# A change to a kernel

A Trainium2 kernel in raw Bass. Each change is traced through the code before it is run; then its result is given, and at the end why.

## The inputs

From the reference program:

~~~python
D_MODEL = 2048
BATCH = 1
SEQ = 256
DEPTH = 2
GRID_W = 64
HEAD_DIM = 128
A_HEADS = 8
A_KV_HEADS = 2
B_HEADS = 4
B_Q_LORA = 512
B_KV_LORA = 256
B_NOPE = 128
B_ROPE = 64
B_V = 128
C_HEADS = 4
WIN_ROWS = 8
WIN_COLS = 16
D_MIX = A_HEADS * HEAD_DIM + B_HEADS * B_V + C_HEADS * HEAD_DIM
Q_BLOCK = 128
ROPE_THETA = 10000.0
NORM_EPS = 1e-6
IN_SPLITS = (
    A_HEADS * HEAD_DIM,
    A_KV_HEADS * HEAD_DIM,
    A_KV_HEADS * HEAD_DIM,
    A_HEADS * HEAD_DIM,
    B_Q_LORA,
    B_KV_LORA,
    B_ROPE,
    B_HEADS * B_V,
    C_HEADS * HEAD_DIM,
    C_HEADS * HEAD_DIM,
    C_HEADS * HEAD_DIM,
    C_HEADS * HEAD_DIM,
)
D_IN = sum(IN_SPLITS)
DEPTH_2 = 1
MIX_WIDTH = D_MODEL
NSA_HEAD_DIM = 64
NSA_HEADS = (MIX_WIDTH // 2) // NSA_HEAD_DIM
NSA_KV_HEADS = max(1, NSA_HEADS // 4)
NSA_GROUP = NSA_HEADS // NSA_KV_HEADS
NSA_WIDTH = NSA_HEADS * NSA_HEAD_DIM
NSA_KV_WIDTH = NSA_KV_HEADS * NSA_HEAD_DIM
CMP_LEN = 32
CMP_STRIDE = 16
CMP_HIDDEN = 128
EPS = 1e-6
def setup_inputs(seed=0):
    out = dict(first_inputs(seed))
    for name, value in second_inputs(seed + 1).items():
        if name != "x":
            out[name + "_2"] = value
    return out
def setup_inputs(seed=0):
    import zlib
    import numpy as np
    out = dict(_drawn_inputs(seed))
    spreads = {}
    factors = {'b_q_norm': 2.673,
     'b_ada_2': 7.85,
     'g_norm_mix_2': 8.0,
     'g_norm_ffn_2': 26.553,
     'g_norm_final_2': 8.058,
     'cmp_pe_k_2': 8.0,
     'cmp_pe_v_2': 43.693,
     'cmp_k_w1_2': 3.299,
     'cmp_k_w2_2': 3.147,
     'g_nsa_out_2': 64.0,
     'g_ret_out_2': 8.0,
     'peer_u_2': 2.669}
    for name, (base, spread) in spreads.items():
        noise = np.random.default_rng([zlib.crc32(name.encode()), seed]).standard_normal(out[name].shape)
        drawn = base * np.exp(spread * noise) if base else spread * noise
        out[name] = __import__('jax').numpy.asarray(drawn.astype(out[name].dtype))
    for name, factor in factors.items():
        out[name] = (out[name] * factor).astype(out[name].dtype)
    return out
~~~

## The kernel

This version passes the check below. Parts that the changes do not touch are left out, as marked.

~~~python
from contextlib import ExitStack
import numpy as np
import concourse.bass as bass
from concourse import mybir
P = 128
F32 = mybir.dt.float32
F32R = mybir.dt.float32r
F16 = mybir.dt.float16
U32 = mybir.dt.uint32
ALU = mybir.AluOpType
ACT = mybir.ActivationFunctionType
AX = mybir.AxisListType.X
SEQ, DM = 256, 2048
T = SEQ // P
KD = DM // P
LAYERS = 2
# ... lines 17 to 20 left out
NSA_HEADS, NSA_D = 16, 64
# ... lines 22 to 27 left out
R = 4
UNIT = 2048
# ... lines 30 to 37 left out
G_EXP = G_WQ + WQ_G
PARTS = 4
PART = KEYS // PARTS
PART_G = PART // R
EXPERT_ORDER = ("U0", "U1", "V0", "U2", "V1", "U3", "V2", "V3")
G_OF = {name: G_EXP + i * PART_G for i, name in enumerate(EXPERT_ORDER)}
HALVED = "V2"
PASS_G = PART_G // 2
# ... lines 46 to 102 left out
class Steps:
    def __init__(self, eng, sem):
        self.eng, self.sem, self.base, self.n = eng, sem, 0, 0
    def region(self, base):
        self.base, self.n = base, 0
    def __call__(self, ins):
        ins.then_inc(self.sem, 1)
        self.n += 1
    def done(self):
        self.eng.wait_ge(self.sem, self.base + self.n)
# ... lines 113 to 120 left out
def block(nc, stream, ada, cond, small, const1, const2, decays, keys, nbr_bias, g_post, g_final, x, out):
    ctx = ExitStack()
    def sb(name, shape, dt=F32):
        return ctx.enter_context(nc.sbuf_tensor(name, shape, dt))
    def sem(name):
        return ctx.enter_context(nc.semaphore(name))
    with ctx:
        X = sb("X", [P, T, DM])
        ring = sb("ring", [P, R, UNIT])
# ... lines 130 to 137 left out
        pairs = []
        with ExitStack() as before_stage:
            pairs.append(before_stage.enter_context(nc.sbuf_tensor("pairs0", [P, 2, 2, SEQ], F32R)))
        stage_h, stage_l = sb("stage_h", [P, 2, SEQ], F32R), sb("stage_l", [P, 2, SEQ], F32R)
# ... lines 142 to 149 left out
        with ExitStack() as before_hh:
            pairs.append(before_hh.enter_context(nc.sbuf_tensor("pairs1", [P, 2, 2, SEQ], F32R)))
        hhl = sb("hhl", [P, KD, 2, SEQ], F32R)
        hh, hl = hhl[:, :, 0, :], hhl[:, :, 1, :]
        wh, wl = sb("wh", [P, 2, UNIT], F32R), sb("wl", [P, 2, UNIT], F32R)
        act_e = [sb("act0", [P, PART, SEQ]), sb("act1", [P, PART, SEQ])]
        ps = ctx.enter_context(nc.psum_tensor("ps", [P, 8, 512], F32))
# ... lines 157 to 190 left out
        gpost = area(ACTS + 6144 + KD * SEQ, DM)
# ... lines 192 to 204 left out
        decay3 = [area(256 + DM, 4, 3 * P), area(WL + 1536, 4, 3 * P)]
# ... lines 206 to 209 left out
        cmp_in = [area(256 + DM, 4, CMP_LEN, NCMP), area(HH + 4096, 4, CMP_LEN, NCMP)]
# ... lines 211 to 218 left out
        flat = [act_e[i][:, :, :].rearrange("p a b -> p (a b)") for i in range(2)]
# ... lines 220 to 238 left out
        gate2row = side
        gfin = area(0, DM, buf=flat[0])
        ysum = [area(4096, T, DM, buf=flat[i]) for i in range(2)]
        ysum2 = area(HH + KD * SEQ, T, DM // 2)
        squares = area(0, T, DM, buf=flat[1])
# ... lines 244 to 255 left out
        grow = area(ACTS + 6144 + KD * SEQ, DM)
# ... lines 257 to 265 left out
        x_done, x_half, xg_done, grow_done = sem("x_done"), sem("x_half"), sem("xg_done"), sem("grow_done")
# ... lines 267 to 291 left out
        rss_done, rrs_done, r_normed = sem("rss_done"), sem("rrs_done"), sem("r_normed")
        r_ready = sem("r_ready")
        nss_done, nrs_done, n_normed, ot_full, ot_done = (sem("nss_done"), sem("nrs_done"), sem("n_normed"),
                                                          sem("ot_full"), sem("ot_done"))
        g1_full = sem("g1_full")
        sc_full, sc_done, sc_done2, routed, rexp_in, rexp_done = sem("sc_full"), sem("sc_done"), sem("sc_done2"), sem("routed"), sem("rexp_in"), sem("rexp_done")
# ... lines 298 to 309 stand in the diff
        TM_N = TM_G + WO_G
        N_TM2 = LAYERS * TM_N
        N_WO2 = N_TM2 + TM2_G
        N_FM = LAYERS * FM_G * R
        N_WQ = N_FM + FM2_G * R
        N_U = N_WQ + WQ_G * R
# ... lines 316 to 318 left out
        def _(sp):
            sp.dma_start(ring[:, 0, :], stream[0]).then_inc(w_ready[0], 16)
            sp.dma_start(SM[:, :], small).then_inc(loaded, 16)
            sp.dma_start(X[:, :, :], x.rearrange("b (t p) d -> p (b t) d", p=P)).then_inc(loaded, 16)
            sp.dma_start(crow, cond.rearrange("p (a b) -> p a b", a=2)).then_inc(cond_ready, 16)
            for s in range(1, R):
                sp.dma_start(ring[:, s, :], stream[s]).then_inc(w_ready[s], 16)
            with sp.Fori(1, GROUPS) as g:
                for s in range(R):
                    sp.wait_ge(lo_done, g * R + (s + 1 - R))
                    sp.dma_start(ring[:, s, :], stream[g * R + s]).then_inc(w_ready[s], 16)
            sp.wait_ge(unit_done, G_OF["V3"] * R)
            sp.dma_start(gfin, g_final).then_inc(gfin_ready, 16)
            for t in range(T):
                sp.wait_ge(fin_ready, t + 1)
                sp.dma_start(out[0, t * P:(t + 1) * P, :], X[:, t, :]).then_inc(out_done, 16)
            sp.wait_ge(out_done, 16 * T)
        @blk.tensor
        def _(pe):
# ... lines 338 to 345 left out
            def split(g, c):
                pe.wait_ge(lo_done, g * R + (c + 1))
# ... lines 348 to 353 left out
            def rows_group(g, n, pair, cols=512, use=None, layer=None, after_first=None, place=(0, 1, 2, 3)):
                pe.wait_ge(tm_free, n + 1)
                for s in range(R):
                    if use is not None:
                        operand_part(use, s)
                    if layer is not None:
                        norm_part(layer, s)
                    split(g, s)
                    for t in range(T):
                        tok = slice(t * P, (t + 1) * P)
                        for kk in range(4):
                            w, k = slice(kk * 512, kk * 512 + cols), 4 * place[s] + kk
                            first, end = s == 0 and kk == 0, s == R - 1 and kk == 3
                            o = ps[:, 2 * pair + t, 0:cols]
                            mm(o, hh[:, k, tok], wh[:, s % 2, w], start=first, stop=False)
                            mm(o, hh[:, k, tok], wl[:, s % 2, w], start=False, stop=False)
                            last = mm(o, hl[:, k, tok], wh[:, s % 2, w], start=False, stop=end)
                    last.then_inc(unit_done, 1)
                    if after_first is not None and s == 0:
                        after_first()
            def up(g, c, n, use=None, halves=None):
                pe.wait_ge(fm_free, n + 1)
                if halves is None:
                    split(g, c)
                else:
                    pe.wait_ge(lo_half, halves)
                for k in range(KD):
                    if halves is not None and k == KD // 2:
                        split(g, c)
                        settle()
                    if use is not None and k % 4 == 0:
                        operand_part(use, k // 4)
                    w = slice(k * P, (k + 1) * P)
                    mm(ps[:, 4 + c, :], wh[:, c % 2, w], hhl[:, k, :, :].rearrange("p a b -> p (a b)"), start=(k == 0), stop=False,
                       skip_group_check=True)
                    last = mm(ps[:, 4 + c, 0:SEQ], wl[:, c % 2, w], hh[:, k, :], start=False, stop=(k == KD - 1),
                              skip_group_check=True)
                last.then_inc(unit_done, 1)
# ... lines 392 to 402 left out
            with pe.Fori(0, LAYERS) as l:
# ... lines 404 to 406 left out
                for p, cols in ((0, 512), (1, TM_END)):
                    rows_group(l * LAYER_G + (TM_G - 2 + p), l * TM_N + (TM_G - 2 + p), p, cols)
                with pe.Fori(0, FM_G) as i:
                    for c in range(R):
                        up(l * LAYER_G + i + TM_G, c, l * FM_C + i * R + c)
                pe.wait_ge(qk_ready, 2 * (l + 1))
                pe.wait_ge(fm_free, (l + 1) * FM_C + R)
                for b in range(5):
                    for half in range(2):
                        for t in range(T):
                            at = (2 * b + half) * HD
# ... lines 418 to 564 left out
            def nscores(i):
                g, br = i // 2, i % 2
                for r in range(4):
                    c, half = nsa_chunk(4 * g + r)
# ... lines 569 to 594 left out
            for i in range(8):
# ... lines 596 to 606 left out
                elif i == 6:
# ... lines 608 to 675 left out
            def batch(n, b, bank):
                pe.wait_ge(hot_done, n + 1)
                for j in range(BATCH):
                    at = (j % 4) * TOKEN_COLS
                    last = mm(ps[:, bank + j // 4, at:at + GATE_PARTS * PART], hot1[:, b, j, :],
                              hot2[:, b, :, j, :], start=True, stop=True)
                last.then_inc(g_full, 1)
# ... lines 683 to 694 stand in the diff
                            up(i + g0, c, i * R + (n0 + c))
                        else:
                            up(i + g0, c, i * R + (n0 + c), halves=i * R + c)
            def down(g, c, first, last_unit):
                split(g, c)
                for t in range(T):
                    tok = slice(t * P, (t + 1) * P)
                    passes = [(stage_h, wh), (stage_h, wl), (stage_l, wh)]
                    for j, (lhs, rhs) in enumerate(passes):
                        for d in range(4):
                            last = mm(ps[:, 4 * t + d, :], lhs[:, c % 2, tok], rhs[:, c % 2, d * 512:(d + 1) * 512],
                                      start=first and j == 0, stop=last_unit and j == 2, skip_group_check=True)
                last.then_inc(unit_done, 1)
            def down_quarter(q):
# ... lines 709 to 715 stand in the diff
                with pe.Fori(g0 + 1, g0 + PART_G - 1) as g:
                    for c in range(R):
                        down(g, c, False, False)
                for c in range(R):
                    down(g0 + PART_G - 1, c, False, c == R - 1)
            def down_half_unit(g, c, p, first, last_unit):
                split(g, c)
                for i2 in range(2):
                    for t in range(T):
                        tok = slice(t * P, (t + 1) * P)
                        for j, (part, rhs) in enumerate(((0, wh), (0, wl), (1, wh))):
                            for d in range(2):
                                at = i2 * (DM // 2) + d * 512
                                last = mm(ps[:, 4 * t + 2 * p + d, :], pairs[c % 2][:, part, i2, tok], rhs[:, c % 2, at:at + 512],
                                          start=first and i2 == 0 and j == 0, stop=last_unit and i2 == 1 and j == 2,
                                          skip_group_check=True)
                last.then_inc(unit_done, 1)
            def down_halves(q):
                pe.wait_ge(g_used, (q + 1) * PART)
                pe.wait_ge(fm_free, N_U + PARTS * PART + R)
                for p in range(2):
# ... lines 737 to 743 stand in the diff
                            down_half_unit(i + g0, c, p, first and c == 0, end and c == R - 1)
                    slots(0, True, False)
                    with pe.Fori(1, PASS_G - 1) as i:
                        slots(i, False, False)
                    slots(PASS_G - 1, False, True)
            for j in range(WQ_G * R):
                up(G_WQ + j // R, j % R, N_WQ + j, use=None if j else LAYERS + 2)
# ... lines 751 to 761 left out
            for c in range(R):
                j = PART - R + c
                if c == 2:
                    pe.wait_ge(g2_done, 1)
# ... lines 766 to 770 left out
                up(G_OF["U0"] + PART_G - 1, c, N_U + j, halves=j)
# ... lines 772 to 777 left out
            down_quarter(PARTS - 1)
        @blk.scalar
        def _(act):
            def f(o, i, func, **kw):
                return nc.scalar.activation(o, i, func, **kw)
            def square_sums(i):
                act.wait_ge(x_done, T * i + 1)
                f(Xn[:, 0, :], X[:, 0, :], ACT.Square, accum_out=ss2[:, 0:1]).then_inc(sq_done, 1)
                for half in range(2):
                    act.wait_ge(x_half if half == 0 else x_done, i + 1 if half == 0 else T * i + 2)
                    cols = slice(half * (DM // 2), (half + 1) * (DM // 2))
                    f(Xn[:, 1, cols], X[:, 1, cols], ACT.Square, accum_out=xs[:, half:half + 1]).then_inc(sq_done, 1)
            def prenorm(i, use, scale, shift, first=0):
                for part in range(4):
# ... lines 792 to 799 left out
                    f(hh[:, 4 * part:4 * part + 4, :], hT[:, 4 * part:4 * part + 4, :], ACT.Copy).then_inc(hh_done, 1)
            def quarters(src):
                return [src[:, 4 * part:4 * part + 4, :] for part in range(4)]
            def high_operand(parts):
                for part in range(4):
                    f(hh[:, 4 * part:4 * part + 4, :], parts[part], ACT.Copy).then_inc(hh_done, 1)
            def high(g, c, free=False, cols=512):
                act.wait_ge(w_ready[c], 16 * (g + 1))
                if not free:
                    act.wait_ge(unit_done, g * R + (c - 1))
                return f(blocks(wh[:, c % 2, :], cols), blocks(ring[:, c, :], cols), ACT.Copy)
            def next_high_halves(g, c):
                g, c = g + (c + 1) // R, (c + 1) % R
                act.wait_ge(unit_done, g * R + (c - 1))
                for half, signal in ((0, hi_half), (1, hi_done)):
                    cols = slice(half * (UNIT // 2), (half + 1) * (UNIT // 2))
                    if half == 0:
                        act.wait_ge(w_ready[c], 16 * (g + 1))
                    f(wh[:, c % 2, cols], ring[:, c, cols], ACT.Copy).then_inc(signal, 1)
            def next_high(g, c, free=False, cols=512):
                high(g + (c + 1) // R, (c + 1) % R, free, cols).then_inc(hi_done, 1)
            def rows_slots(dst, g, col, pair, free=False, cols=512, after=512):
                for c in range(R):
                    next_high(g, c, free and c == 0, cols if c < R - 1 else after)
                rows_out(dst, g, col, pair, cols)
            def rows_out(dst, g, col, pair, cols=512):
                act.wait_ge(unit_done, g * R + R)
                f(dst[:, :, bass.ds(col, cols)], ps[:, 2 * pair:2 * pair + 2, 0:cols], ACT.Copy).then_inc(tm_free, 1)
            def half_out(dst, g, c, chunk):
                act.wait_ge(unit_done, g * R + (c + 1))
                f(dst[:, chunk, :], ps[:, 4 + c, SEQ:2 * SEQ], ACT.Copy).then_inc(half_done, 1)
# ... lines 831 to 834 left out
            high(0, 0, True).then_inc(hi_done, 1)
# ... lines 836 to 838 left out
            with act.Fori(0, LAYERS) as l:
                square_sums(l)
                for b in range(8):
# ... lines 842 to 844 left out
                    for k in (2 * b, 2 * b + 1):
                        ins = f(hh[:, k, :], ps[:, b, (k % 2) * SEQ:(k % 2 + 1) * SEQ], ACT.Copy, scale=gcol[:, k:k + 1])
                    ins.then_inc(nh_done, 1)
# ... lines 848 to 863 left out
                for b in range(0, 5, 2):
                    act.wait_ge(tr_full, 8 * l + (b + 1))
                    f(qkT[:, 2 * b:2 * b + 2, :], ps[:, b, :], ACT.Copy).then_inc(tr_done, 1)
# ... lines 867 to 881 left out
                f(qnT, ps[:, 4:6, :], ACT.Copy).then_inc(lat_done, 1)
                act.wait_ge(unit_done, gl * R + 3)
                f(knT, ps[:, 4:6, :], ACT.Copy).then_inc(lat_done, 1)
                act.wait_ge(unit_done, gl * R + 4)
                f(vB, ps[:, 6:8, :], ACT.Copy).then_inc(lat_done, 1)
                act.sem_inc(hi_done, R)
                gw0 = l * LAYER_G + (TM_G + FM_G + LAT_G)
                def high_heads(part):
                    at = 4 * PLACE[part]
                    f(hh[:, at:at + 4, :], OT[:, 4 * part:4 * part + 4, :], ACT.Copy).then_inc(hh_done, 1)
                for j in range(ROUNDS):
                    if j < ROUNDS - 2:
                        act.wait_ge(t_full, ROUNDS * l + (j + 1))
                        f(probT[j % 2], ps[:, 4:6, :], ACT.Copy).then_inc(pt_done, 1)
                        exps(j + 2)
                    if j == 2:
                        high(gw0, 0).then_inc(hi_done, 1)
# ... lines 899 to 906 left out
                f(probT[1], ps[:, 4:6, :], ACT.Copy).then_inc(pt_done, 1)
# ... lines 908 to 957 left out
            act.sem_inc(hi_done, R)
# ... lines 959 to 978 left out
            for i in range(8):
                act.wait_ge(n_t, i + 1)
                f(nprobT_flat[:, 0:8 * P], ps[:, 4:6, :], ACT.Copy).then_inc(n_pt, 1)
# ... lines 982 to 993 left out
            def nsa_chunks(first):
                for c in range(first, first + 4):
                    act.wait_ge(ot_full, c // 2 + 1)
                    f(OT2[0][:, c, :], ps[:, 2 + (c // 2) % 2, (c % 2) * SEQ:(c % 2 + 1) * SEQ], ACT.Copy,
                      scale=c2("g_nsa")[:, c:c + 1]).then_inc(ot_done, 1)
            def high_part(part, src):
                f(hh[:, 4 * part:4 * part + 4, :], src, ACT.Copy).then_inc(hh_done, 1)
            act.wait_ge(n_full, 8)
            high(G_WO2, 0).then_inc(hi_done, 1)
# ... lines 1003 to 1019 left out
            for i in range(WO_G):
                for c in range(R):
                    if i or c > 1:
                        next_high(G_WO2 + i, c)
                    if i == 1 and c == 0:
                        act.wait_ge(g1_full, 1)
                        act.wait_ge(hl_done, (LAYERS + 2) * 4)
                        f(grow.rearrange("p (a b) -> p a b", a=4), ps[:, 4:8, :], ACT.Copy).then_inc(grow_done, 1)
                    if i and c >= R - T:
                        t = c - (R - T)
                        act.wait_ge(xg_done, i)
                        f(lsquares[:, t, 0:512], X[:, t, (i - 1) * 512:i * 512], ACT.Square,
# ... lines 1032 to 1034 left out
            act.wait_ge(x_done, T * (LAYERS + 2))
            for t in range(T):
                f(Xn[:, t, (WO_G - 1) * 512:DM], X[:, t, (WO_G - 1) * 512:DM], ACT.Square,
# ... lines 1038 to 1040 left out
            def high_v(g, c, q):
                high(g, c)
                chunk = (g - G_OF[f"V{q}"]) * R + c
                f(stage_h[:, c % 2, :], act_e[q % 2][:, chunk, :], ACT.Copy).then_inc(hi_done, 1)
            def high_pair(g, c, chunk):
                high(g, c)
                f(pairs[c % 2][:, 0, :, :], act_e[0][:, bass.ds(chunk, 2), :], ACT.Copy).then_inc(hi_done, 1)
            def down_halves(q):
                for p in range(2):
                    g0 = G_OF[HALVED] + p * PASS_G
                    with act.Fori(0, PASS_G - 1) as i:
                        for c in range(R):
                            high_pair(i + (g0 + (c + 1) // R), (c + 1) % R, i * (2 * R) + 2 * (c + 1))
                    for c in range(R - 1):
                        high_pair(g0 + PASS_G - 1, c + 1, PART - 2 * R + 2 * (c + 1))
                    if p == 0:
                        high_pair(g0 + PASS_G, 0, 0)
                    else:
                        high(G_OF["V3"], 0)
                        act.wait_ge(g_used, PARTS * PART)
                        f(stage_h[:, 0, :], act_e[1][:, 0, :], ACT.Copy).then_inc(hi_done, 1)
                        act.wait_ge(x_done, T * (LAYERS + 5))
                    act.wait_ge(unit_done, (g0 + PASS_G) * R)
                    f(ysum2[:, 0, :], ps[:, 2 * p:2 * p + 2, :], ACT.Copy).then_inc(y_used, 1)
            def down_slots(g, q):
                for c in range(R):
                    high_v(g + (c + 1) // R, (c + 1) % R, q)
            def up_quarter(q):
# ... lines 1069 to 1075 stand in the diff
                        for c in range(R):
                            if c < R - 1 or not ends:
                                next_high_halves(g, c)
                            if c or not begins:
                                half_out(dst, g + (c - 1) // R, (c - 1) % R, j0 + (c - 1))
                            if not begins:
                                shape(dst, n + (c - 4), j0 + (c - 4), ACT.Gelu_apprx_tanh)
                    slots(g0, 0, n0, begins=True)
                    act.wait_ge(g2_full, 1)
                    f(gate2row, ps[:, 0:4, :], ACT.Copy).then_inc(g2_done, 1)
                    with act.Fori(1, PART_G - 1) as i:
                        slots(i + g0, i * R, i * R + n0)
# ... lines 1088 to 1090 left out
                    slots(g, chunk, n0 + chunk, ends=True)
                else:
                    for c in range(R):
# ... lines 1094 to 1096 left out
                        if c > 1:
                            shape(dst, n0 + c - 2, c - 2, ACT.Gelu_apprx_tanh)
                    with act.Fori(1, PART_G - 1) as i:
                        for c in range(R):
                            next_high(i + g0, c)
                            half_out(dst, i + (g0 + (c - 1) // R), (c - 1) % R, i * R + (c - 1))
                            shape(dst, i * R + (n0 + c - 2), i * R + (c - 2), ACT.Gelu_apprx_tanh)
                    for c in range(R - 1):
                        high(g, c + 1).then_inc(hi_done, 1)
                        half_out(dst, g + (c - 1) // R, (c - 1) % R, chunk + c - 1)
                        shape(dst, n0 + chunk + c - 2, chunk + c - 2, ACT.Gelu_apprx_tanh)
# ... lines 1108 to 1117 stand in the diff
                    half_out(dst, g, R - 1, PART - 1)
                    for j in range(PART - R, PART):
                        shape(dst, n0 + j, j, ACT.Gelu_apprx_tanh)
                else:
                    half_out(dst, g, R - 2, PART - 2)
                    shape(dst, n0 + PART - 3, PART - 3, ACT.Gelu_apprx_tanh)
                    half_out(dst, g, R - 1, PART - 1)
                    for j in (PART - 2, PART - 1):
                        shape(dst, n0 + j, j, ACT.Gelu_apprx_tanh)
            def down_quarter(q):
                g0 = G_OF[f"V{q}"]
                with act.Fori(g0, g0 + PART_G - 1) as g:
                    down_slots(g, q)
                g = g0 + PART_G - 1
                for c in range(R - 1):
                    high_v(g, c + 1, q)
                if q < PARTS - 2:
                    high(g + 1, 0).then_inc(hi_done, 1)
# ... lines 1136 to 1141 left out
            f(score[:, 0], ps[:, 0:4, :], ACT.Copy).then_inc(sc_done, 1)
# ... lines 1143 to 1152 left out
            f(ysum[1][:, 0, :], ps[:, 0:4, :], ACT.Copy).then_inc(y_used, 1)
            act.wait_ge(x_done, T * (LAYERS + 3 + PARTS))
            for t in range(T):
                f(squares[:, t, :], X[:, t, :], ACT.Square, accum_out=ss2[:, t:t + 1]).then_inc(fss_done, 1)
        @blk.gpsimd
        def _(pool):
            steps = Steps(pool, pool_step)
            pl = nc.gpsimd
            def rsqrt(parts, mean, out_ap, signal):
                pool.sem_inc(pool_passed, 1)
                for o, src, n in parts:
                    steps(pl.tensor_scalar(o, src, 1.0 / n, EPS, ALU.mult, ALU.add))
                steps.done()
                pl.tensor_tensor(out_ap, mean, power[:, 0:mean.shape[-1]], ALU.pow).then_inc(signal, 1)
            def rstd_of(i, wait_sem, signal):
                pool.wait_ge(wait_sem, 3 * (i + 1))
                pool.sem_inc(pool_passed, 1)
                steps(pl.tensor_tensor(ss2[:, 1:2], xs[:, 0:1], xs[:, 1:2], ALU.add))
                steps.done()
                rsqrt([(ms2, ss2, DM)], ms2, rstd2, signal)
            def group_squares(signal):
                steps(pl.tensor_tensor(yhalf, ypart[:, :, 0:2], ypart[:, :, 2:4], ALU.add))
                steps.done()
                steps(pl.tensor_tensor(ss2, yhalf[:, :, 0], yhalf[:, :, 1], ALU.add))
                steps.done()
                rsqrt([(ms2, ss2, DM)], ms2, rstd2, signal)
            def modulation(first, n):
                with pool.Fori(0, n // 2) as i:
# ... lines 1181 to 1186 left out
            with pool.Fori(0, LAYERS) as l:
# ... lines 1188 to 1202 left out
                pl.tensor_tensor(nb8, nb8, c1("nbr")[:, None, :].to_broadcast([P, 8, SEQ]), ALU.add).then_inc(bias_masked, 1)
# ... lines 1204 to 1212 left out
            pool.wait_ge(x_done, T * (LAYERS + 1))
# ... lines 1214 to 1242 left out
            for j in range(1, PART):
                c = j % R
                for half in range(2):
                    cols = slice(half * (UNIT // 2), (half + 1) * (UNIT // 2))
                    if half:
                        pool.wait_ge(hi_done, u0 + j + 1)
                    else:
                        pool.wait_ge(hi_half, j)
                    pl.tensor_tensor(wl[:, c % 2, cols], ring[:, c, cols], wh[:, c % 2, cols].bitcast(F32),
                                     ALU.subtract).then_inc(lo_done if half else lo_half, 1)
# ... lines 1253 to 1255 left out
        def _(dve):
# ... lines 1257 to 1259 left out
            def normed(i):
                dve.wait_ge(prs_done, i + 1)
                for block in range(4):
                    cols = slice(block * 512, (block + 1) * 512)
                    for t in range(T):
                        ts(Xn[:, t, cols], X[:, t, cols], rstd2[:, t:t + 1], None, ALU.mult).then_inc(xn_done, 1)
            def prenorm(i, use, scale, shift, first=0):
                normed(i)
                def shifted(part):
                    b = 2 * part
                    dve.wait_ge(ht_full, 8 * i + (b + 1))
                    for kk in range(2):
                        k = 2 * b + kk
                        o, src = hT[:, k, :], ps[:, (b + first) % 8, kk * SEQ:(kk + 1) * SEQ]
                        ts(o, src, scale(k), shift(k), ALU.mult, ALU.add).then_inc(ht_dve, 1)
# ... lines 1275 to 1284 left out
            def low_part(src, use, part, at=None):
# ... lines 1286 to 1288 left out
                tt(hl[:, k, :], src, hh[:, k, :].bitcast(F32), ALU.subtract).then_inc(hl_done, 1)
# ... lines 1290 to 1294 left out
            def low(g, c, cols=512):
                dve.wait_ge(hi_done, g * R + (c + 1))
                return tt(blocks(wl[:, c % 2, :], cols), blocks(ring[:, c, :], cols), blocks(wh[:, c % 2, :].bitcast(F32), cols),
                          ALU.subtract)
            def next_low(g, c, cols=512):
                low(g + (c + 1) // R, (c + 1) % R, cols).then_inc(lo_done, 1)
            def column_sum(dst, n, c, chunk):
                dve.wait_ge(half_done, n + 1)
                tt(dst[:, chunk, :], dst[:, chunk, :], ps[:, 4 + c, 0:SEQ], ALU.add).then_inc(fm_free, 1)
# ... lines 1304 to 1309 left out
            def take_modulation(part):
                first, end = MOD_CUTS[part], MOD_CUTS[part + 1]
                cols = slice(first, end)
                pair = mod_parts[:, 2 * first:2 * end].rearrange("p (a b) -> p a b", b=2)
                dve.wait_ge(a_used, 2 * end + 2)
                tt(mod[:, cols], pair[:, :, 0], pair[:, :, 1], ALU.add).then_inc(mod_sum, 1)
                dve.wait_ge(mod_sum, part + 1)
                tt(mod[:, cols], mod[:, cols], small_of("b_ada")[:, cols], ALU.add).then_inc(mod_done, 1)
# ... lines 1318 to 1330 left out
            low(0, 0).then_inc(lo_done, 1)
# ... lines 1332 to 1335 left out
            dve.sem_inc(x_done, 2)
# ... lines 1337 to 1339 left out
            with dve.Fori(0, LAYERS) as l:
# ... lines 1341 to 1346 left out
                for b in range(8):
                    dve.wait_ge(nh_done, l * 8 + (b + 1))
                    for k in (2 * b, 2 * b + 1):
                        ins = stt(hl[:, k, :], ps[:, b, (k % 2) * SEQ:(k % 2 + 1) * SEQ], gcol[:, k:k + 1],
                                  hh[:, k, :].bitcast(F32), ALU.mult, ALU.subtract)
                    ins.then_inc(nl_done, 1)
# ... lines 1353 to 1426 left out
                def maxima(j):
# ... lines 1428 to 1432 left out
                    if i == 3:
                        dve.wait_ge(bias_masked, l + 1)
                        dve.wait_ge(t_full, ROUNDS * l + (j - 1))
                        stt(prob[buf].rearrange("p h t k -> p (h t k)"), pair.rearrange("p h k -> p (h k)"), HD ** -0.5,
                            nbias[:, 2 * buf:2 * buf + 2].rearrange("p h t k -> p (h t k)"), ALU.mult, ALU.add).then_inc(s_masked, 1)
# ... lines 1438 to 1458 left out
                for t in range(T):
                    ins = rotate(qpe[:, t], ps[:, 6, t * 256:(t + 1) * 256].rearrange("p (h n) -> p h n", h=4), qpe2[:, t],
# ... lines 1461 to 1463 left out
                    else:
                        st.done()
                        ins.then_inc(qpe_ready, 1)
# ... lines 1467 to 1472 left out
                dve.sem_inc(lo_done, R)
                dve.wait_ge(shaped, (l + 1) * GATE_CHUNKS)
                g0 = l * LAYER_G + (TM_G + FM_G + LAT_G)
                for j in range(ROUNDS):
# ... lines 1477 to 1482 left out
                    if j == ROUNDS - 2:
                        low(g0, 0).then_inc(lo_done, 1)
# ... lines 1485 to 1519 left out
                stt(X[:, 0, :], Y[:, 0, :], rstd2[:, 0:1], X[:, 0, :], ALU.mult, ALU.add).then_inc(x_done, 1)
                for half in range(2):
                    w = slice(half * (DM // 2), (half + 1) * (DM // 2))
                    stt(X[:, 1, w], Y[:, 1, w], rstd2[:, 1:2], X[:, 1, w], ALU.mult, ALU.add).then_inc(x_done if half else x_half, 1)
                dve.wait_ge(x_done, T * l + 2 * T)
# ... lines 1525 to 1528 left out
            def scales(a, j):
                stt(gsc[:, a, :], mod[:, j * KD:(j + 1) * KD], 1.0, g_pre[:, LAYERS + a, :], ALU.add, ALU.mult).then_inc(gsc_done, 1)
# ... lines 1531 to 1606 left out
            for half in range(2):
                rows = slice(half * 64, half * 64 + 64)
                v.tensor_copy(kcz[rows, half * 2:half * 2 + 2, 0:NCMP],
                              ps[rows, 5, half * 2 * NCMP:(half * 2 + 2) * NCMP].rearrange("p (a b) -> p a b", a=2)).then_inc(kc_done, 1)
            dve.wait_ge(kc_full, 2)
            dve.wait_ge(unit_done, G_CMP * R + R)
            dve.sem_inc(lo_done, R)
# ... lines 1614 to 1630 left out
            tt(cprob, cprob, cmx.unsqueeze(2).to_broadcast([P, 32, NCMP]), ALU.subtract).then_inc(cs_done, 1)
# ... lines 1632 to 1658 left out
            def taken(i):
# ... lines 1660 to 1665 left out
                tt(o, o, ntmp.rearrange("p t r d -> p t (r d)"), ALU.add).then_inc(n_out, 1)
# ... lines 1667 to 1687 left out
            for j in range(2 * T):
                heads = onsa[:, 8 * j:8 * j + 8, :].rearrange("p (f r) d -> p r f d", f=2)
                w = cw[:, 8 * j:8 * j + 8].rearrange("p (r f) -> p r f", f=2)
                ins = tt(heads, ps[:, 4 + j, :].rearrange("p (r f d) -> p r f d", f=2, d=NSA_D),
# ... lines 1692 to 1694 left out
                else:
                    ins.then_inc(co_done, 1)
# ... lines 1697 to 1723 left out
            low(G_WO2, 0).then_inc(lo_done, 1)
# ... lines 1725 to 1737 left out
            for j in range(WO_G * R):
# ... lines 1739 to 1742 left out
                if i and c == 1:
# ... lines 1744 to 1748 left out
                    tt(X[:, :, w], X[:, :, w], Y[:, :, w], ALU.add).then_inc(xg_done, 1)
# ... lines 1750 to 1754 left out
            tt(X[:, :, w], X[:, :, w], Y[:, :, w], ALU.add).then_inc(x_done, T)
# ... lines 1756 to 1758 left out
            dve.wait_ge(x_done, T * (LAYERS + 2))
            prenorm(LAYERS + 1, LAYERS + 2, lambda k: gsc[:, 1, k:k + 1], lambda k: mod[:, 3 * KD + k:3 * KD + k + 1], 4)
            def low_v(g, c, q):
                low(g, c)
                chunk = (g - G_OF[f"V{q}"]) * R + c
                tt(stage_l[:, c % 2, :], act_e[q % 2][:, chunk, :], stage_h[:, c % 2, :].bitcast(F32),
                   ALU.subtract).then_inc(lo_done, 1)
# ... lines 1766 to 1774 left out
            summed = [0]
            def next_sum(lag=1):
                summed[0] += 1
                j = summed[0] - 1 - lag
                if 0 <= j < PART:
                    column_sum(act_e[0], N_U + j, j % R, j)
            def top16(rows, values, indices):
# ... lines 1782 to 1788 left out
                next_sum()
# ... lines 1790 to 1792 left out
                next_sum()
# ... lines 1794 to 1796 left out
                next_sum()
# ... lines 1798 to 1800 left out
                next_sum()
# ... lines 1802 to 1804 left out
            for t in range(T):
# ... lines 1806 to 1809 left out
                st(tt(cand, hv[:, :, 0, :].unsqueeze(3).to_broadcast([P, PEER_HEADS, TOPK, TOPK]),
                      hv[:, :, 1, :].unsqueeze(2).to_broadcast([P, PEER_HEADS, TOPK, TOPK]), ALU.add))
# ... lines 1812 to 1821 left out
                for s, which in ((0, pick_fi), (1, pick_fj)):
# ... lines 1823 to 1829 left out
                    st(v.tensor_reduce(route[:, s, t, :], m3, AX, ALU.add))
                    next_sum()
                    st.done()
                gates = route[:, 2, t, :].rearrange("p (h k) -> p h k", h=PEER_HEADS)
                tt(gates, top_v, top_v[:, :, 0:1].to_broadcast([P, PEER_HEADS, TOPK]), ALU.subtract).then_inc(rexp_in, 1)
            while summed[0] < PART - R - 3:
                next_sum()
            for t in range(T):
                gates = route[:, 2, t, :].rearrange("p (h k) -> p h k", h=PEER_HEADS)
                dve.wait_ge(rexp_done, t + 1)
                st(v.tensor_reduce(hs[:, 0:8], gates, AX, ALU.add))
# ... lines 1841 to 1845 left out
            while summed[0] < PART - R + 1:
                next_sum()
# ... lines 1848 to 1856 left out
            st(stt(of_batches(gate_left), of_batches(ps[:, 2, 0:SEQ]), GATE_SCALE, gate_at[:, :, 0, :, 0], ALU.mult, ALU.subtract))
# ... lines 1858 to 1878 left out
            def gate_sum(n, bank, b):
                dve.wait_ge(g_full, n + 1)
                src = ps[:, bank:bank + 2, :].rearrange("p k c -> p (k c)").rearrange("p (t s i) -> p i t s", t=BATCH, s=4)
                v.tensor_reduce(gsum[b], src[:, :, :, 0:GATE_PARTS], AX, ALU.add).then_inc(sum_step, 1)
            def gated(q, n, t0, b):
                dve.wait_ge(sum_step, n + 1)
                o = act_e[q % 2][:, :, bass.ds(t0, BATCH)]
                stt(o, gsum[b], 1.0 / GATE_SCALE, o, ALU.mult, ALU.mult).then_inc(g_used, 1)
            def first_batch(q):
                hot_first(0, 0)
                hot_second(q, q * PART, 0, 0)
            def gate_ahead(q, n, t0, c):
                hot_first(t0 + BATCH, (c + 1) % 2)
                hot_second(q, n + 1, t0 + BATCH, (c + 1) % 2)
# ... lines 1893 to 1919 stand in the diff
                   ALU.subtract).then_inc(lo_done, 1)
            def take_half(p):
                dve.wait_ge(unit_done, (G_OF[HALVED] + (p + 1) * PASS_G) * R)
                tt(ysum2[:, 1, :], ps[:, 4 + 2 * p:6 + 2 * p, :].rearrange("p a b -> p (a b)"),
# ... lines 1924 to 1930 stand in the diff
                    tt(X[:, t, cols], X[:, t, cols], ysum2[:, t, :], ALU.add).then_inc(x_done, 1)
                dve.wait_ge(x_done, T * (LAYERS + 5 + p))
            def down_halves(q):
                for p in range(2):
                    g0, b0 = G_OF[HALVED] + p * PASS_G, p * PASS_G * R
                    n0, bank = (q + 1) * PART + b0, 2 * (1 - p)
                    if p:
                        take_half(0)
                    with dve.Fori(0, PASS_G - 1) as i:
                        for c in range(R):
                            gate_ahead(q + 1, i * R + (n0 + c), i * (R * BATCH) + (b0 + c) * BATCH, c)
                            gate_take(q + 1, i * R + (n0 + c), i * (R * BATCH) + (b0 + c) * BATCH, c, bank, 4)
                            low_pair(i + (g0 + (c + 1) // R), (c + 1) % R, i * (2 * R) + 2 * (c + 1))
# ... lines 1944 to 1946 left out
                    for c in range(R):
                        n, t0 = n0 + i * R + c, (b0 + i * R + c) * BATCH
# ... lines 1949 to 1951 left out
                        if c < R - 1:
                            low_pair(g0 + i, c + 1, PART - 2 * R + 2 * (c + 1))
                        elif p == 0:
                            low_pair(g0 + i + 1, 0, 0)
                        else:
                            gate_sum(n, bank + 4 * (c % 2), c % 2)
                            gated(q + 1, n, t0, c % 2)
                            dve.wait_ge(g_used, PARTS * PART)
                            low_v(G_OF["V3"], 0, q + 1)
            def up_quarter(q):
                g0 = G_OF[f"U{q}"]
                if q > 1:
# ... lines 1964 to 1974 stand in the diff
                    gate_ahead(q - 1, n + c, t0 + c * BATCH, c)
# ... lines 1976 to 1989 stand in the diff
                g0 = G_OF[f"V{q}"]
                with dve.Fori(g0, g0 + PART_G - 1) as g:
                    for c in range(R):
                        low_v(g + (c + 1) // R, (c + 1) % R, q)
                for c in range(R - 1):
                    low_v(g0 + PART_G - 1, c + 1, q)
# ... lines 1996 to 2005 stand in the diff
            down_quarter(1)
            up_quarter(3)
            dve.wait_ge(shaped, SHAPED_U + PARTS * PART)
            down_halves(2)
            take_half(1)
# ... lines 2011 to 2018 stand in the diff
                stt(X[:, t, :], X[:, t, :], rstd2[:, t:t + 1], gfin, ALU.mult, ALU.mult).then_inc(fin_ready, 1)
def rows_units(w):
    g = w.shape[1] // 512
    return w.reshape(4, 4, P, g, 512).transpose(3, 0, 2, 1, 4).reshape(4 * g, P, UNIT)
def cols_units(w):
# ... lines 2024 to 2038 left out
def weight_stream(a):
    empty = np.zeros((1, P, UNIT), np.float32)
    units = []
    for l in range(LAYERS):
# ... lines 2043 to 2045 left out
        pad = np.zeros((DM, TM_W - 2880), np.float32)
# ... lines 2047 to 2063 left out
    qo = q.reshape(DM, NSA_HEADS, NSA_D)[:, order.reshape(-1)].reshape(DM, 1024)
# ... lines 2065 to 2071 left out
    v = a["peer_v_2"][0].reshape(KEYS, KEYS, DM).transpose(1, 0, 2)
    for name in EXPERT_ORDER:
        q = int(name[1])
        w = (u if name[0] == "U" else v)[q * PART:(q + 1) * PART]
        if name == HALVED:
            w = w.reshape(PART // 2, 2, P, 2, DM // 2).transpose(3, 0, 2, 1, 4).reshape(PART, P, UNIT)
# ... lines 2078 to 2086 left out
def rotary(n):
    half = n // 2
    inv = (1.0 / (np.float32(10000.0) ** (np.arange(0, half, 2, dtype=np.float32) / np.float32(half)))).astype(np.float32)
# ... lines 2090 to 2164 left out
~~~

## The check

Each version is built for the chip and then run in the instruction-level simulator with its race detector on. The run must end, and the outputs must be finite and agree with the reference within bounds. A version can fail by a data race, a semaphore race, a deadlock, NaN or inf, wrong values, a read of memory that it has not written, or a refusal by the build. The simulator fills memory that was never written with NaN and refuses most reads of bytes that still belong to an earlier tile.

## Change 1, to the kernel above

~~~diff
--- before.py
+++ after.py
@@ -298,12 +298,12 @@
         rt_full = sem("rt_full")
         keys_ready = sem("keys_ready")
         hi_done, lo_done = sem("hi_done"), sem("lo_done")
-        hi_half, lo_half = sem("hi_half"), sem("lo_half")
+        hi_half, lo_half, low_step = sem("hi_half"), sem("lo_half"), sem("low_step")
         hh_done, hl_done = sem("hh_done"), sem("hl_done")
         nh_done, nl_done = sem("nh_done"), sem("nl_done")
         hot_step, sum_step, hot_done, g_full, g_used = sem("hot_step"), sem("sum_step"), sem("hot_done"), sem("g_full"), sem("g_used")
         g2_full, g2_done = sem("g2_full"), sem("g2_done")
-        y_used = sem("y_used")
+        y_used, y_bank, y_gate = sem("y_used"), sem("y_bank"), sem("y_gate")
         gfin_ready = sem("gfin_ready")
         frs_done, fss_done, out_done = sem("frs_done"), sem("fss_done"), sem("out_done")
         fin_ready = sem("fin_ready")
@@ -683,12 +683,17 @@
             def up_quarter(q):
                 g0, n0 = G_OF[f"U{q}"], N_U + q * PART
                 b0 = (q - 1) * PART
-                if q > 1:
-                    pe.wait_ge(y_used, 2 * (q - 1))
                 if q == 0:
                     for c in range(R):
                         up(g0, c, n0 + c, halves=c if c else None)
-                with pe.Fori(0 if q else 1, PART_G if q else PART_G - 1) as i:
+                elif q > 1:
+                    for c in range(R):
+                        if c < 2:
+                            pe.wait_ge(y_gate, 2 * (q - 2) + c + 1)
+                        batch(b0 + c, c % 2, 2 * (c % 2))
+                        pe.wait_ge(y_bank, R * (q - 2) + c + 1)
+                        up(g0, c, n0 + c)
+                with pe.Fori(0 if q == 1 else 1, PART_G if q else PART_G - 1) as i:
                     for c in range(R):
                         if q:
                             batch(i * R + (b0 + c), c % 2, 2 * (c % 2))
@@ -709,7 +714,7 @@
                 pe.wait_ge(g_used, (q + 1) * PART)
                 pe.wait_ge(fm_free, N_U + min(q + 2, PARTS) * PART + R)
                 if q == PARTS - 1:
-                    pe.wait_ge(y_used, 2 * PARTS)
+                    pe.wait_ge(y_used, 4)
                 g0 = G_OF[f"V{q}"]
                 for c in range(R):
                     down(g0, c, c == 0, False)
@@ -737,7 +742,7 @@
                     g0, n0 = G_OF[HALVED] + p * PASS_G, (q + 1) * PART + p * PASS_G * R
                     if p:
                         pe.wait_ge(g_used, n0)
-                        pe.wait_ge(y_used, 2 * q + 2)
+                        pe.wait_ge(y_used, 2)
                     def slots(i, first, end):
                         for c in range(R):
                             batch(i * R + (n0 + c), c % 2, 4 * (c % 2) + 2 * (1 - p))
@@ -1069,7 +1074,9 @@
                 g0, dst = G_OF[f"U{q}"], act_e[q % 2]
                 if q > 1:
                     act.wait_ge(unit_done, g0 * R)
-                    f(ysum[q % 2][:, 0, :], ps[:, 0:4, :], ACT.Copy).then_inc(y_used, 1)
+                    for half in range(2):
+                        cols = slice(half * (DM // 2), (half + 1) * (DM // 2))
+                        f(ysum[q % 2][:, 0, cols], ps[:, 2 * half:2 * half + 2, :], ACT.Copy).then_inc(y_gate, 1)
                 g, chunk, n0 = g0 + PART_G - 1, PART - R, N_U + q * PART
                 if q == 0:
                     def slots(g, j0, n, begins=False, ends=False):
@@ -1108,10 +1115,11 @@
                 if q == 0:
                     high(g + 1, 0).then_inc(hi_done, 1)
                 elif q == PARTS - 1:
+                    high(g + 1, 0).then_inc(hi_half, 1)
                     act.wait_ge(g_used, q * PART)
-                    high_pair(g + 1, 0, 0)
+                    f(pairs[0][:, 0, :, :], act_e[0][:, 0:2, :], ACT.Copy).then_inc(hi_done, 1)
                 else:
-                    high(g + 1, 0)
+                    high(g + 1, 0).then_inc(hi_half, 1)
                     act.wait_ge(g_used, q * PART)
                     f(stage_h[:, 0, :], act_e[(q - 1) % 2][:, 0, :], ACT.Copy).then_inc(hi_done, 1)
                 if q == 0:
@@ -1893,27 +1901,49 @@
             def gate_take(q, n, t0, c, bank=0, apart=2):
                 gate_sum(n, bank + apart * (c % 2), c % 2)
                 gated(q, n, t0, c % 2)
-            def gate_slots(q, g, i, begins=False):
+            def gate_slots(q, g, i, begins=False, pieces=None):
                 dst = act_e[(q + 1) % 2]
                 for c in range(R):
                     n, t0 = i * R + (q * PART + c), i * R * BATCH + c * BATCH
                     gate_ahead(q, n, t0, c)
                     gate_take(q, n, t0, c)
                     low(g + (c + 1) // R, (c + 1) % R).then_inc(lo_done, 1)
+                    if pieces is not None and 0 <= pieces + c < 12:
+                        add_piece(q - 1, pieces + c)
                     if c or not begins:
                         column_sum(dst, i * R + (N_U + (q + 1) * PART + c - 1), (c - 1) % R, i * R + (c - 1))
+            def block_of(p):
+                return slice(p * 512, (p + 1) * 512)
             def take_sum(q):
                 y = ysum[q % 2]
-                dve.wait_ge(g2_done, 1)
+                for p in range(R):
+                    tt(y[:, 1, block_of(p)], ps[:, 4 + p, :], gate2row[:, block_of(p)], ALU.mult).then_inc(y_bank, 1)
+            def add_piece(q, piece):
+                y, (p, step) = ysum[q % 2], divmod(piece, 3)
+                w = block_of(p)
+                if piece == 0:
+                    dve.wait_ge(y_gate, 2 * (q + 1))
+                    dve.wait_ge(y_bank, R * (q + 1))
+                st.done()
+                if step == 0:
+                    st(tt(y[:, 0, w], y[:, 0, w], gate2row[:, w], ALU.mult))
+                else:
+                    ins = tt(X[:, step - 1, w], X[:, step - 1, w], y[:, step - 1, w], ALU.add)
+                    if p == R - 1:
+                        ins.then_inc(x_done, 1)
+                    else:
+                        st(ins)
+            def take_last():
+                y = ysum[1]
                 tt(y[:, 1, :], ps[:, 4:8, :].rearrange("p a b -> p (a b)"), gate2row, ALU.mult).then_inc(y_used, 1)
-            def add_sum(q):
-                y = ysum[q % 2]
-                dve.wait_ge(y_used, 2 * (q + 1) + 2 * (q // 3))
+            def add_last():
+                y = ysum[1]
+                dve.wait_ge(y_used, 6)
                 st(tt(y[:, 0, :], y[:, 0, :], gate2row, ALU.mult))
                 st.done()
                 for t in range(T):
                     tt(X[:, t, :], X[:, t, :], y[:, t, :], ALU.add).then_inc(x_done, 1)
-                dve.wait_ge(x_done, T * (LAYERS + 3 + q + q // 3))
+                dve.wait_ge(x_done, T * (LAYERS + 3 + PARTS))
             def low_pair(g, c, chunk):
                 low(g, c)
                 tt(pairs[c % 2][:, 1, :, :], act_e[0][:, bass.ds(chunk, 2), :], pairs[c % 2][:, 0, :, :].bitcast(F32),
@@ -1924,7 +1954,7 @@
                    gate2row[:, p * (DM // 2):(p + 1) * (DM // 2)], ALU.mult).then_inc(y_used, 1)
             def add_half(p):
                 cols = slice(p * (DM // 2), (p + 1) * (DM // 2))
-                dve.wait_ge(y_used, 2 * (PARTS - 2) + 2 * (p + 1))
+                dve.wait_ge(y_used, 2 * (p + 1))
                 st(tt(ysum2[:, 0, :], ysum2[:, 0, :], gate2row[:, cols], ALU.mult))
                 st.done()
                 for t in range(T):
@@ -1964,11 +1994,17 @@
                     dve.wait_ge(unit_done, g0 * R)
                     take_sum(q - 2)
                 dve.wait_ge(shaped, SHAPED_U + q * PART)
-                gate_slots(q - 1, g0, 0, True)
-                if q > 1:
-                    add_sum(q - 2)
-                with dve.Fori(1, PART_G - 1) as i:
-                    gate_slots(q - 1, i + g0, i)
+                if q == 1:
+                    gate_slots(0, g0, 0, True)
+                    with dve.Fori(1, PART_G - 1) as i:
+                        gate_slots(0, i + g0, i)
+                else:
+                    gate_slots(q - 1, g0, 0, True, -1)
+                    for i in range(1, 4):
+                        gate_slots(q - 1, g0 + i, i, False, R * i - 1)
+                    dve.wait_ge(x_done, T * (LAYERS + 1 + q))
+                    with dve.Fori(4, PART_G - 1) as i:
+                        gate_slots(q - 1, i + g0, i)
                 g, n, t0 = g0 + PART_G - 1, q * PART - R, SEQ - R * BATCH
                 dst, chunk = act_e[q % 2], PART - R
                 for c in range(R - 1):
@@ -1976,14 +2012,17 @@
                     gate_take(q - 1, n + c, t0 + c * BATCH, c)
                     low(g, c + 1).then_inc(lo_done, 1)
                     column_sum(dst, N_U + q * PART + chunk + c - 1, (c - 1) % R, chunk + c - 1)
+                if q == PARTS - 1:
+                    first_batch(q)
                 gate_sum(n + R - 1, 2 * ((R - 1) % 2), (R - 1) % 2)
                 gated(q - 1, n + R - 1, t0 + (R - 1) * BATCH, (R - 1) % 2)
-                dve.wait_ge(g_used, q * PART)
+                dve.wait_ge(hi_half, PART - 1 + q)
+                tt(wl[:, 0, :], ring[:, 0, :], wh[:, 0, :].bitcast(F32), ALU.subtract).then_inc(low_step, 1)
+                dve.wait_ge(hi_done, (g + 1) * R + 1)
                 if q == PARTS - 1:
-                    low_pair(g + 1, 0, 0)
-                    first_batch(q)
+                    tt(pairs[0][:, 1, :, :], act_e[0][:, 0:2, :], pairs[0][:, 0, :, :].bitcast(F32), ALU.subtract).then_inc(lo_done, 1)
                 else:
-                    low_v(g + 1, 0, q - 1)
+                    tt(stage_l[:, 0, :], act_e[(q - 1) % 2][:, 0, :], stage_h[:, 0, :].bitcast(F32), ALU.subtract).then_inc(lo_done, 1)
                 for j in (PART - 2, PART - 1):
                     column_sum(dst, N_U + q * PART + j, j % R, j)
             def down_quarter(q):
@@ -1996,10 +2035,12 @@
                 if q < PARTS - 2:
                     first_batch(q + 1)
                     low(g0 + PART_G, 0).then_inc(lo_done, 1)
-            while summed[0] < PART + 1:
+            first_batch(0)
+            while summed[0] < PART:
                 next_sum()
+            dve.wait_ge(lo_done, G_OF["U1"] * R)
             low(G_OF["U1"], 0).then_inc(lo_done, 1)
-            first_batch(0)
+            next_sum()
             up_quarter(1)
             down_quarter(0)
             up_quarter(2)
@@ -2011,8 +2052,8 @@
             add_half(1)
             down_quarter(3)
             dve.wait_ge(unit_done, GROUPS * R)
-            take_sum(3)
-            add_sum(3)
+            take_last()
+            add_last()
             dve.wait_ge(frs_done, 1)
             dve.wait_ge(gfin_ready, 16)
             for t in range(T):
~~~

### Trace

1. Hunks in order.
- Semaphores `low_step`, `y_bank`, `y_gate` are new.
- PE `up_quarter`: group 0 is unrolled for q of 2 and 3, with waits on `y_gate` and `y_bank`.
- PE `down_quarter` and `down_halves`: the `y_used` constants become 4 and 2.
- ACT: `ysum` row 0 is copied in two halves; the first `high` of the next part increments `hi_half` ahead of the `g_used` wait.
- DVE: `take_sum` goes by bank, `add_piece` spreads the sum over groups 0 to 3, `take_last`/`add_last` serve part 3, and the `g2_done` wait goes.
- DVE `add_half` constant changes; the end of `up_quarter` splits low weight from low operand; `first_batch(3)` moves earlier.
- DVE: `first_batch(0)` and one `column_sum` move around `low(G_OF["U1"], 0)`, with a new `lo_done` wait.

2. Counts for the drained sums. For q=2 ACT makes `y_gate` 1, 2; for q=3 it makes 3, 4. PE waits `2 * (q - 2) + c + 1`: 1, 2, then 3, 4. `add_piece(q - 1, ...)` inside `gate_slots` receives 0 and 1 and waits 2 and 4. `y_bank` reaches 4, then 8; PE waits 1..4 and 5..8, DVE 4 and 8. Each semaphore has one incrementing engine. The counts agree.

3. Which bank does PE overwrite first? `batch(b0 + c, c % 2, 2 * (c % 2))`: c=0 writes banks 0 and 1 after ACT's first half (banks 0:2); c=1 writes 2 and 3 after the second. c=2 returns to bank 0 and waits only `hot_done` 35 (b0=32). That hot is issued in `gate_ahead` of batch 33, after `gated` of batch 32 has waited `sum_step`, so the read of bank 0 is finished. `up(g0, c, ...)` writes bank 4+c after `y_bank` c+1, which is the read of that bank. PE in bank 4 beside DVE in bank 5 is a different bank, which the Trainium skill's PSUM page measures as clean. Closed.

4. Does group 0 starve? PE's batch 32 needs `first_batch(1)`, issued in `down_quarter(0)`; unit (g0,0) needs the `low(g0 + PART_G, 0)` there. DVE's `take_sum` waits only `unit_done`, already due. DVE then needs batch 32, which needs only `y_gate` 1 from ACT. Piece 0 sits at c=1 and needs `y_gate` 2, which ACT gives with no further wait. The PE loop resumes at i=1 for q=2, 3, and still at 0 for q=1 and at 1 for q=0. No cycle.

5. Pieces. With `pieces=-1`: group 0 runs 0, 1, 2; group 1 runs 3..6; group 2 runs 7..10; group 3 runs 11 and the bound 12 stops the rest. Step 0 scales `y[:, 0, w]`; steps 1 and 2 add rows 0 and 1 to X. `st.done()` before each piece orders the scale before the add. Only pieces 10 and 11 increment `x_done`: 8 becomes 10, then 12; the wait `T * (LAYERS + 1 + q)` is 10 and 12. All calls are outside Fori, so the Python count `st.n` holds.

6. Can ACT overwrite `ysum` while pieces still use it? `ysum` starts at float 4096 of `act_e`, chunk 16, with SEQ=256. Row 0 is chunks 16..23, row 1 chunks 24..31. `half_out` of chunk 16 needs unit (g0+4, 0), whose `lo_done` comes from DVE in group 3 at c=3. By then pieces up to 8 are complete, because the `st.done()` of pieces 9 to 11 waited for them; chunks 16..21 need pieces 0..7. Chunk 22 needs unit (g0+5, 2), whose low DVE issues after the `x_done` wait that covers pieces 10 and 11, piece 9 being covered by `st.done()`. Closed by `dve.wait_ge(x_done, T * (LAYERS + 1 + q))`.

7. With `g2_done` gone from DVE, who orders `gate2row`? PE waits `g2_done` at c==2 of the last U0 group, before the units whose `unit_done` DVE awaits at `g0 * R`. The chain reaches DVE.

8. `y_used` now counts: ACT p=0 and `take_half(0)` make 2, p=1 makes 4, the last pair 6. PE waits 2 before pass 1 and 4 before `down_quarter(3)`; `add_half` waits 2 and 4, `add_last` 6. `x_done` goes 12, 14, 16, 18, matching T*7, T*8 and the last T*9, which ACT also awaits.

9. `hi_half`. U0 gives one per `next_high_halves`: 32 slots less the omitted last one, 31 = PART-1. Then q=1, 2, 3 give 32, 33, 34; DVE waits `PART - 1 + q`. Pool's waits stop at 31 and the increments all come from ACT, so no other increment substitutes. `high` awaits `unit_done` of the unit two before, so both `wh[0]` and `wl[0]` are free.

10. DVE's removed `g_used` wait: its operand subtraction awaits `hi_done (g + 1) * R + 1`, which ACT increments only after `act.wait_ge(g_used, q * PART)`. That covers the gated writes and the high operand. `low_step` is never awaited; the `wl` write precedes the `lo_done` instruction on DVE, the relation that `low_v` already relies on, with its first subtraction carrying no increment. ACT's early `high` needs no g_used, and DVE's last `gated` precedes its new wait, so no loop arises. For q=3, `pairs[0]` lies where the stages were, whose last readers (V1) finished before U3.

11. `first_batch(3)` now precedes `gate_sum` of batch 95, which reads banks 2 and 3, and PE batch 96 writes `4 * 0 + 2 * (1 - 0)` = banks 2 and 3. Could PE pass on an early `hot_done` 97? `down_halves` starts with `pe.wait_ge(g_used, (q + 1) * PART)` = 96, which follows batch 95's `gated`. Hot buffer 0 was last read by batch 94, already summed. Closed.

12. Start of U1. `lo_done` is incremented by Pool for U0 units 1..31 and by DVE for U1. The former order came through the sum of chunk 31; now `dve.wait_ge(lo_done, G_OF["U1"] * R)` holds DVE until Pool's last increment, so PE's exact counts keep their meaning. `while summed[0] < PART` ends with chunk 30, and the final `next_sum` gives 31. Pool's unit 31 does not need sum 31, and PE's unit 31 needs bank 7 freed by sum 27. No deadlock. `first_batch(0)` runs earlier beside U0's last units; the hot areas' addresses are in left-out lines, and batch 0 on PE still follows all of U0.

13. Operands: tt with one PSUM input and SBUF output on VectorE, and ACT PSUM to SBUF, are legal; shapes are 512 by 512 and 1024 against two banks. Integers replace loop values in groups 1 to 3 harmlessly. Semaphore totals cannot be formed; growth is three.

14. Weighing: the riskiest access is the piecewise use of `ysum` while ACT refills `act_e`, closed in step 6 by `st.done()` and the `x_done` wait; next is batch 96, closed by `g_used`. No fault was found. The forecast is that the version passes, with residual risk in the unseen placement of the hot buffers.

Verdict before the run: it passes the check (chance of passing: 86 in 100).

### Result

The version passed the check. It also gave the right result on a Trainium2 chip.

## Why change 1 passed

A near version failed with a semaphore race:

~~~text
SemaphoreRace: DVE (I-13156) increments semaphore 210:lo_done from 256 to 257 and is not ordered after SP (I-15233)'s wait for it >= 256, which can be met by Pool (I-10369) (incremented it to 256) and also by this update: on hardware the wait may pass after either.
~~~

From that version to this one:

~~~diff
--- before.py
+++ after.py
@@ -2039,4 +2039,5 @@
             while summed[0] < PART:
                 next_sum()
+            dve.wait_ge(lo_done, G_OF["U1"] * R)
             low(G_OF["U1"], 0).then_inc(lo_done, 1)
             next_sum()
~~~

The place most easily broken is the handover of `lo_done` from Pool (U0) to DVE (U1). The old loop `while summed[0] < PART + 1:` summed chunk 31 before `low(G_OF["U1"], 0)`. That sum awaited `half_done`, which follows PE's last U0 unit and so Pool's last increment. The change stops at chunk 30 and moves the remaining `next_sum()` after the low.

What is left inside `low` is a wait on `hi_done`. ACT's `high` for that unit awaits `unit_done` only one short of U0's end, so it does not cover Pool's last subtraction. `dve.wait_ge(lo_done, G_OF["U1"] * R)` restores the order.

The near version differs by that line alone. Its message has DVE going "from 256 to 257" while SP's wait for 256 can be met by Pool "and also by this update". The value 256 fits `G_OF["U1"] * R` and, in SP's loop, the refill of ring slot 3. Passing early, SP could overwrite the weights Pool still subtracts from; that outcome on a chip is not run. The rule is the message's: a wait must not be satisfiable by a second, unordered increment. In the new version DVE's increment follows Pool's.

The trace in hindsight. The forecast was right. Step 12 decided it: it saw that `lo_done` has two incrementing engines, that the former order came through the sum of chunk 31, and that the new wait "holds DVE until Pool's last increment". The near run confirms that this line is needed, though the message names SP's wait where the step spoke of PE's counts. Step 14 ranked the `ysum` pieces as riskiest. Step 12 left the hot buffers' addresses to lines not printed and step 13 left the semaphore total unformed; the pass settles both for this check.

To carry over. When an increment of a semaphore shared by two engines moves ahead of a wait that ordered it after the other engine's last increment, check that something still orders it after that last increment or after each wait that counts that increment, or a third engine's wait can be met by either.
